# A change to a kernel

A Trainium2 kernel in Tile. Each change is traced through the code before it is run; then its result is given, and at the end why.

## The inputs

From the reference program:

~~~python
D_MODEL = 1024
BATCH = 1
SEQ = 512
DEPTH = 2
N_Q_HEADS = 8
N_KV_HEADS = 2
HEAD_DIM = 64
Q_GROUP = N_Q_HEADS // N_KV_HEADS
WINDOW = 128
BLOCK = 128
ROPE_THETA = 500000.0
ROT_DIM = HEAD_DIM // 4
ATTN_WIDTH = N_Q_HEADS * HEAD_DIM
KV_WIDTH = N_KV_HEADS * HEAD_DIM
NEG_INF = -1e30
CONV_WIDTH = D_MODEL // 2
CONV_K = 3
SSM_WIDTH = D_MODEL // 2
SSM_GROUP = 16
SSM_GROUPS = SSM_WIDTH // SSM_GROUP
SSM_STATE = 64
DT_MIN = 1e-3
DT_MAX = 1e-1
N_BRANCH = 3
GATE_WIDTH = N_BRANCH * D_MODEL
FFN_HIDDEN = -(-8 * D_MODEL // (3 * 256)) * 256
NORM_EPS = 1e-6
IN_SIZES = (ATTN_WIDTH, KV_WIDTH, KV_WIDTH, CONV_WIDTH, CONV_WIDTH, CONV_WIDTH, SSM_WIDTH, GATE_WIDTH)
IN_COLS = sum(IN_SIZES)
IN_SPLITS = tuple(int(v) for v in np.cumsum(IN_SIZES)[:-1])
kernel_name = "hybrid_gated_swa_conv_s5_block"
~~~

The reference program's inputs, by name, type and shape:

~~~text
x: float32 [1, 512, 1024]
norm_mix: float32 [2, 1024]
w_in: float32 [2, 1024, 5888]
b_gate: float32 [2, 3072]
attn_sinks: float32 [2, 8]
w_attn_o: float32 [2, 512, 1024]
conv_w: float32 [2, 3, 512]
w_conv_o: float32 [2, 512, 1024]
ssm_a_re: float32 [2, 32, 64]
ssm_a_im: float32 [2, 32, 64]
ssm_b_re: float32 [2, 32, 64, 16]
ssm_b_im: float32 [2, 32, 64, 16]
ssm_c_re: float32 [2, 32, 16, 64]
ssm_c_im: float32 [2, 32, 16, 64]
ssm_d: float32 [2, 512]
ssm_log_dt: float32 [2, 32]
w_ssm_glu: float32 [2, 512, 512]
w_ssm_o: float32 [2, 512, 1024]
w_mix_o: float32 [2, 1024, 1024]
norm_ffn: float32 [2, 1024]
w_ffn_in: float32 [2, 1024, 5632]
w_ffn_out: float32 [2, 2816, 1024]
norm_final: float32 [1024]
~~~

## The kernel

This version passes the check below. Parts that the changes do not touch are left out, as marked.

~~~python
from contextlib import ExitStack
import numpy as np
import concourse.bass as bass
import concourse.tile as tile
from concourse import mybir
from concourse._compat import with_exitstack
F32 = mybir.dt.float32
F32R = mybir.dt.float32r
I32 = mybir.dt.int32
AF = mybir.ActivationFunctionType
ALU = mybir.AluOpType
PSUM = bass.MemoryType.PSUM
P = 128
D = 1024
S = 512
DEPTH = 2
KT = D // P
NH = 8
NKV = 2
HD = 64
NB = S // P
ROT = 16
HALF = ROT // 2
THETA = 500000.0
CW = 512
GRP = 16
NSTATE = 64
TJ = 4
NCK = S // TJ
FFN = 2816
EPS = 1e-6
SSM_AT = [
# ... lines 33 to 37 left out
TAB_AT = [(0, 3), (20, 21)]
ATT_AT, ATT_LAG = (0, 1, 3, 5, 7), 4
FGROUPS = [(0, 6), (6, 12), (12, 18), (18, 22)]
NPLAIN = 5
NF = FFN // P
HS = S // 2
OFF_K, OFF_V, OFF_CB, OFF_CC, OFF_CX, OFF_U, OFF_G = 512, 640, 768, 1280, 1792, 2304, 2816
V_NM, V_NF, V_BG, V_CW, V_SD, V_SK, V_LEN = 0, 8, 16, 40, 52, 56, 64
V_FIN = DEPTH * V_LEN
V_ALL = V_FIN + 8
@with_exitstack
def hybrid_kernel(ctx, tc, xin, wst, wsp, vec, ssp, ssb, sbt, cst, out):
    nc = tc.nc
    V, A, T = nc.vector, nc.scalar, nc.tensor
    cp = ctx.enter_context(tc.tile_pool(name="cp", bufs=1))
    wp = ctx.enter_context(tc.tile_pool(name="wp", bufs=3))
    up = ctx.enter_context(tc.tile_pool(name="up", bufs=1))
    sp = ctx.enter_context(tc.tile_pool(name="sp", bufs=2))
    ps = ctx.enter_context(tc.tile_pool(name="ps", bufs=1, space=PSUM))
    dr = ctx.enter_context(tc.tile_pool(name="dr", bufs=1, space=bass.MemoryType.DRAM))
    NU2 = 62
    NHI, NLO, NRAW, AHEAD = 5, 5, 5, 2
    def u2(shape, dt=F32, name="u2"):
        return up.tile(shape, dt, tag="u2", bufs=NU2, name=name)
    def mmps(shape, name):
        return ps.tile(shape, F32, tag="mm", bufs=4, name=name)
    def auxps(shape, name):
        return ps.tile(shape, F32, tag="aux", bufs=4, name=name)
    def small(shape, name, dt=F32, bufs=2):
        return sp.tile(shape, dt, tag=name, bufs=bufs, name=name)
    vecs = cp.tile([P, V_ALL], F32, name="vecs")
    csts = cp.tile([P, 4 * P + NB * ROT + 2 * GRP], F32, name="csts")
    mask = csts[:, 0 : 3 * P]
    ident = csts[:, 3 * P : 4 * P]
    rope = csts[:, 4 * P : 4 * P + NB * ROT].rearrange("p (n two e) -> p n two e", n=NB, two=2)
    same_h = csts[:, 4 * P + NB * ROT :].rearrange("p (g h) -> p g h", g=2)
    ones = cp.tile([P, P], F32, name="ones")
    nc.gpsimd.memset(ones, 1.0)
    A.activation(small([P, 1], "warm"), ones[:, 0:1], AF.Square)
    pwarm = mmps([P, P], "pwarm")
    for _ in range(9):
        T.matmul(pwarm, ones, ones, start=True, stop=True)
    items = []
    def plan(*sizes):
        for n in sizes:
            items.append((plan.chunks, n))
            plan.chunks += 1
    plan.chunks = 0
    pairs = 0
    for l in range(DEPTH):
        plan(*[1024] * 22)
        for b in range(3):
            plan(*([1024] * KT + [S] * 12 if b == 2 else [1024] * 2 + [S, 1024] * 6 + [S] * 2))
        plan(*[1024] * KT)
        for f0, f1 in FGROUPS:
            for f in range(f0, f1):
                if f < NPLAIN:
                    plan(1024, 1024)
                else:
                    items.append((pairs, None))
                    pairs += 1
            per = 8 // (f1 - f0)
            plan(*[per * (f1 - f0) * P] * (8 // per))
    plan(1024)
    ready = []
    loaded = [0]
    raws = []
    def wraw(name="raw", dt=F32):
        return wp.tile([P, 1024], dt, tag="raw", bufs=NRAW, name=name)
    def whi(name="whi", dt=F32R):
        return wp.tile([P, 1024], dt, tag="whi", bufs=NHI, name=name)
    def wlo(name="wlo", dt=F32R):
        return wp.tile([P, 1024], dt, tag="wlo", bufs=NLO, name=name)
    def fetch_chunk(queue=nc.sync, parts=1):
        i, n = items[loaded[0]]
        loaded[0] += 1
        if n is None:
            r1, r2, r4 = wraw("r1"), wraw("r2"), u2([P, S], F32, "r4")
            queue.dma_start(r2, wsp[i, :, 1024:2048])
            queue.dma_start(r1, wsp[i, :, 0:1024])
            nc.gpsimd.dma_start(r2, wsp[i, :, 2048:3072], accum_op=ALU.add)
            queue.dma_start(r4, wsp[i, :, 2048 : 2048 + S])
            raws.append((r1, r2, r4))
            return None
        raw = wraw()
        n //= parts
        cuts = [slice(j * n, (j + 1) * n) for j in range(parts)]
        for c in cuts:
            dma = queue.dma_start(raw[:, c], wst[i, :, c])
        raws.append((raw, cuts))
        return dma
    def lo_of(lo, raw, hi):
        V.tensor_tensor(out=lo, in0=raw, in1=hi.bitcast(F32), op=ALU.subtract)
        return lo
    def item_steps():
        if not raws:
            fetch_chunk()
        got = raws.pop(0)
        if len(got) == 2:
            raw, cuts = got
            hi, lo = whi(), wlo()
            for c in cuts:
                A.copy(hi[:, c], raw[:, c])
                yield
                lo_of(lo[:, c], raw[:, c], hi[:, c])
                yield
            ready.append((hi, lo))
            return
        r1, r2, r4 = got
        a, b = slice(0, S), slice(S, 2 * S)
        h1 = whi("h1")
        A.copy(h1, r1)
        r3 = wraw("r3")
        V.tensor_tensor(out=r3[:, a], in0=r2[:, a], in1=r1[:, a], op=ALU.add)
        V.tensor_tensor(out=r3[:, b], in0=r3[:, a], in1=r1[:, b], op=ALU.add)
        yield
        h2 = whi("h2")
        A.copy(h2, r2)
        p1 = (h1, lo_of(wlo("l1"), r1, h1))
        yield
        h3 = whi("h3")
        A.copy(h3, r3)
        p2 = (h2, lo_of(wlo("l2"), r2, h2))
        yield
        h4 = u2([P, S], F32R, "h4")
        A.copy(h4, r4)
        p3 = (h3, lo_of(wlo("l3"), r3, h3))
        yield
        p4 = (h4, lo_of(u2([P, S], F32R, "l4"), r4, h4))
        part = lambda p, c: (p[0][:, c], p[1][:, c])
        ready.append(
            dict(a11=part(p1, a), a12=part(p1, b), s1=part(p2, a), s3=part(p2, b),
                 s2=part(p3, a), s4=part(p3, b), a22=part(p4, a))
        )
    def load_chunk():
        for _ in item_steps():
            pass
    def next_is_pair(n=0):
        i = loaded[0] - len(raws) + n
        return i < len(items) and items[i][1] is None
    def chunk():
        while len(ready) <= AHEAD and (raws or loaded[0] < len(items)) and not next_is_pair():
            load_chunk()
        if not ready:
            load_chunk()
        return ready.pop(0)
    def mm3(o, w, x, start, stop, more=False):
        (wh, wl), (xh, xl) = w, x
        for i, (a, b) in enumerate(((wh, xh), (wh, xl), (wl, xh))):
            T.matmul(o, a, b, start=start and i == 0, stop=stop and i == 2, skip_group_check=more)
    def gemm(o, w, kcols, xs):
        n = len(xs)
        for k in range(n):
            c = kcols(k)
            mm3(o, (w[0][:, c], w[1][:, c]), xs[k], k == 0, k == n - 1)
    def split(src, scale, shape=(P, S), hi=None, lo=None, on_v=False):
        if hi is None:
            hi, lo = u2(list(shape), F32R, "hi"), u2(list(shape), F32R, "lo")
        if scale is None:
            A.copy(hi, src)
            V.tensor_tensor(out=lo, in0=src, in1=hi.bitcast(F32), op=ALU.subtract)
        else:
            if on_v:
                V.tensor_scalar(out=hi, in0=src, scalar1=scale, scalar2=None, op0=ALU.mult)
            else:
                A.activation(hi, src, AF.Copy, scale=scale)
            V.scalar_tensor_tensor(
                out=lo, in0=src, scalar=scale, in1=hi.bitcast(F32), op0=ALU.mult, op1=ALU.subtract
            )
        return hi, lo
    def norm_accumulate(x, ssum, n=S):
        sq = u2([P, n], F32, "sq")
        A.activation(sq, x, AF.Square)
        if ssum is None:
            return sq
        V.tensor_tensor(out=ssum, in0=ssum, in1=sq, op=ALU.add)
        return ssum
    def norm_steps(ssum, got, n=NB, bank=auxps):
        pm = bank([P, n], "pm")
        parts = ssum if isinstance(ssum, list) else [ssum]
        for i in range(n):
            for j, part in enumerate(parts):
                T.matmul(
                    pm[:, i : i + 1], part[:, i * P : (i + 1) * P], ones[:, 0:1],
                    start=j == 0, stop=j == len(parts) - 1,
                )
        ms = small([P, n], "n_ms")
# ... lines 225 to 241 left out
        for i in range(n):
            T.transpose(pr[:, i * P : (i + 1) * P], y[:, i : i + 1].to_broadcast([P, P]), ident)
        got += [y, pr]
        yield
    def broadcast_of(pr, want_r2=False):
        rb = u2([P, S], F32, "rb")
        A.copy(rb, pr)
        r2 = None
        if want_r2:
            r2 = u2([P, S], F32, "r2")
            V.tensor_tensor(out=r2, in0=rb, in1=rb, op=ALU.mult)
        return rb, r2
    def vcol(l, base, i):
        return vecs[:, l * V_LEN + base + i : l * V_LEN + base + i + 1]
    def ts(out, in0, s1, s2, o0, o1=None):
        if s2 is None:
            V.tensor_scalar(out=out, in0=in0, scalar1=s1, scalar2=None, op0=o0)
        else:
            V.tensor_scalar(out=out, in0=in0, scalar1=s1, scalar2=s2, op0=o0, op1=o1)
        return out
    def tt(out, a, b, op):
        V.tensor_tensor(out=out, in0=a, in1=b, op=op)
        return out
    def stt(out, a, s, b, o0, o1):
        V.scalar_tensor_tensor(out=out, in0=a, scalar=s, in1=b, op0=o0, op1=o1)
        return out
    KC = lambda k: slice(k * P, (k + 1) * P)
    PARTS = [(g2, j) for g2 in range(2) for j in range(TJ)]
    def rows_of_part(g2, j):
        return slice((g2 * TJ + j) * GRP, (g2 * TJ + j + 1) * GRP)
    xt = [u2([P, S], F32, "x") for _ in range(KT)]
    fetch_chunk(nc.scalar, 2)
    for k in range(KT):
        nc.sync.dma_start(xt[k], xin[:, k])
        if k == 0:
            nc.sync.dma_start(vecs, vec)
        if k == 3:
            fetch_chunk()
    xg = []
    first = item_steps()
    with tc.manual_schedule(engines={mybir.EngineType.DVE, mybir.EngineType.Activation}):
        for k in range(KT):
            if k == 4:
                load_chunk()
                third = fetch_chunk()
            if k < 2:
                next(first)
            xg.append(split(xt[k], vcol(0, V_NM, k), on_v=k < 4))
            if k < 2:
                next(first)
            if k == 1:
                next(first, None)
    with tc.issue_after(third.ins):
        nc.sync.dma_start(csts, cst)
    def u_products(ssum):
        pus, got = [auxps([P, S], "pu") for _ in range(4)], []
        norm = norm_steps(ssum, got, bank=mmps)
        for kk in range(4):
            w = chunk()
            for k2 in range(2):
                k = 2 * kk + k2
                for o in range(4):
                    c = slice(k2 * S + o * P, k2 * S + (o + 1) * P)
                    mm3(pus[o], (w[0][:, c], w[1][:, c]), xg[k], k == 0, k == KT - 1)
                if k == 5:
                    next(norm)
        return pus, norm, got
    def u_evacuated(pus, norm, got):
        next(norm)
        rb, r2 = broadcast_of(got[1], True)
        uts = []
        for o in range(4):
            if o % 2 == 0:
                both = whi("uts", F32).rearrange("p (o q c) -> p o q c", o=2, q=4)
            u = u2([P, TJ, NCK], F32, "uperm")
            tt(
                u.rearrange("p j c -> p c j"), pus[o].rearrange("p (c j) -> p c j", j=TJ),
                rb.rearrange("p (c j) -> p c j", j=TJ), ALU.mult,
            )
            ut = both[:, o % 2]
            for g2, jr in PARTS:
                (nc.sync if o == 3 else nc.gpsimd).dma_start(ut[rows_of_part(g2, jr)], u[g2::2, TJ - 1 - jr])
            uts.append(ut)
        return uts, got[0], rb, r2
    def q_products(pq, ws, kks, ns):
        for kk in kks:
            for n in ns:
                for k in (2 * kk, 2 * kk + 1):
                    c = slice((k % 2) * S, (k % 2) * S + S)
                    mm3(
                        pq[n], [xg[k][i][:, n * P : (n + 1) * P] for i in range(2)],
                        [ws[kk][i][:, c] for i in range(2)], k == 0, k == KT - 1,
                    )
    def first_products(ssum):
        u = u_products(ssum)
        pq, ws = [mmps([P, S], "pqb") for _ in range(NB - 1)], [chunk()]
        q_products(pq, ws, [0], range(NB - 1))
        u = u_evacuated(*u)
        ws.append(chunk())
        q_products(pq, ws, [1], range(NB - 1))
        pq.append(mmps([P, S], "pqb"))
        q_products(pq, ws, [0, 1], [NB - 1])
        return u + ((pq, ws),)
    load_chunk()
    ssum = None
    for k in range(KT):
        ssum = norm_accumulate(xt[k], ssum)
    uts, rcol, rb, r2, qprod = first_products(ssum)
    NQ = 16
    LQ = DEPTH * NQ
    sspt = cp.tile([P, 3, LQ], F32, name="sspt")
    with tc.issue_after(third.ins):
        nc.sync.dma_start(sspt, ssp)
    hb = cp.tile([P, DEPTH, 24], F32, name="hb")
    sink8 = cp.tile([P, DEPTH, NH], F32, name="sink8")
    for l in range(DEPTH):
# ... lines 358 to 360 left out
    def tiny(dt=F32, shape=(P, LQ)):
        _n[0] += 1
        return cp.tile(list(shape), dt, name=f"ssm_c{_n[0]}")
    def tmp(dt=F32, shape=(P, LQ)):
        return sp.tile(list(shape), dt, tag="ssm_tmp", bufs=8, name="ssm_tmp")
    MAGIC = 12582912.0
    def round_of(x, factor):
        k = tmp()
        ts(k, x, factor, MAGIC, ALU.mult, ALU.add)
        k2 = tmp()
        ts(k2, k, MAGIC, None, ALU.subtract)
        return k2
    def exp_of(x0):
# ... lines 374 to 383 left out
        ei = sp.tile([P, LQ], I32, tag="ssm_ei", bufs=1, name="ssm_ei")
# ... lines 385 to 401 left out
        def poly(n0):
            cs = [(-1) ** i / fact[2 * i + n0] for i in range(7)]
            p = ts(tmp(), h2, cs[6], None, ALU.mult)
            for i in range(5, 0, -1):
                p = stt(tmp(), p, cs[i], h2, ALU.add, ALU.mult)
            return p, cs[0]
# ... lines 408 to 412 left out
    def double_angle(c, s):
        s2 = stt(tiny(), s, 2.0, c, ALU.mult, ALU.mult)
        t = tt(tmp(), s, s, ALU.mult)
        c2 = ts(tiny(), t, -2.0, 1.0, ALU.mult, ALU.add)
        return c2, s2
# ... lines 418 to 421 left out
    pw = cp.tile([P, 2, TJ + 1, LQ], F32, name="pw")
# ... lines 423 to 426 left out
    for lo_, hi_, by in ((2, 3, 1), (3, 5, 2)):
        n = hi_ - lo_
        dst = [pw[:, i, lo_:hi_] for i in range(2)]
        src = [pw[:, i, lo_ - by : hi_ - by] for i in range(2)]
        m = [pw[:, i, by : by + 1].to_broadcast([P, n, LQ]) for i in range(2)]
        t1 = sp.tile([P, 4, LQ], F32, tag="pw_t1", bufs=1, name="pw_t1")
        t2 = sp.tile([P, 4, LQ], F32, tag="pw_t2", bufs=1, name="pw_t2")
# ... lines 434 to 455 left out
    cph, sph = c1_, s1_
    r4 = er
    for _ in range(2):
        cph, sph = double_angle(cph, sph)
        r4 = tt(tiny(), r4, r4, ALU.mult)
    pf = cp.tile([P, 2, TJ, LQ], F32, name="pf")
    fb = [f.unsqueeze(1).to_broadcast([P, TJ, LQ]) for f in (f_re, f_im)]
    p1 = [pw[:, i, 1 : TJ + 1] for i in range(2)]
    t1 = sp.tile([P, TJ, LQ], F32, tag="pw_t1", bufs=1, name="pw_t1")
    t2 = sp.tile([P, TJ, LQ], F32, tag="pw_t2", bufs=1, name="pw_t2")
# ... lines 466 to 474 left out
    pfs = cp.tile([P, 2, P], F32, name="pfs")
    A.copy(pfs, pft)
    pfd = dr.tile([TJ, DEPTH, NQ, 2, 2, NSTATE], F32, name="pfd")
    nc.sync.dma_start(pfd.rearrange("j l q i g s -> (j l q) (i g s)"), pfs.rearrange("p i n -> p (i n)"))
    bd = cp.tile([P, 2, NQ, 2, GRP], F32, name="bd")
    nc.gpsimd.memset(bd, 0.0)
    kpad = cp.tile([P, 2, 2 * TJ - 1, GRP], F32, name="kpad")
    nc.gpsimd.memset(kpad, 0.0)
    def cplx(o_re, o_im, a, b, t1, t2):
        tt(t1, a[0], b[0], ALU.mult)
        tt(t2, a[1], b[1], ALU.mult)
        tt(o_re, t1, t2, ALU.subtract)
        tt(t1, a[0], b[1], ALU.mult)
        tt(t2, a[1], b[0], ALU.mult)
        tt(o_im, t1, t2, ALU.add)
    def cplx_apart(o, a, b, shape, neg_im=False):
        t = u2([P, 2] + shape[1:], F32, "apt")
        t1, t2 = t[:, 0], t[:, 1]
        for i in range(2):
            tt(t1, a[0], b[i], ALU.mult)
            tt(t2, a[1], b[1 - i], ALU.mult)
            for g2 in range(2):
                rows = slice(g2 * 64, g2 * 64 + 64)
                if i == 0:
                    tt(o[0][rows, :, g2], t1[rows], t2[rows], ALU.subtract)
                elif neg_im:
                    stt(o[1][rows, :, g2], t1[rows], -1.0, t2[rows], ALU.mult, ALU.subtract)
                else:
                    tt(o[1][rows, :, g2], t1[rows], t2[rows], ALU.add)
    def ssm_params(l, store):
        qs = slice(l * NQ, (l + 1) * NQ)
        b_c = wraw("b_c").rearrange("p (i q h) -> p i q h", i=4, q=NQ)
        with tc.issue_after(third.ins):
            nc.sync.dma_start(b_c, ssb[:, l])
        fb = [f[:, qs].unsqueeze(2).to_broadcast([P, NQ, GRP]) for f in (f_re, f_im)]
        cplx_apart([bd[:, 0], bd[:, 1]], [b_c[:, 0], b_c[:, 1]], fb, [P, NQ, GRP])
        store.append(b_c)
    def ssm_tables(l, half, store):
        nq = NQ // 2
        qs = slice(l * NQ + half * nq, l * NQ + (half + 1) * nq)
        tc_, tn_ = (wlo("tab", F32).rearrange("p (q c) -> p q c", q=nq) for _ in range(2))
        store.append((tc_, tn_))
        V.memset(tc_[:, :, 0:1], 1.0)
        V.memset(tn_[:, :, 0:1], 0.0)
        c, s = cph[:, qs], sph[:, qs]
        n = 1
        while n < NCK:
            t1 = u2([P, nq, NCK // 2], F32, "tabt")[:, :, :n]
            t2 = u2([P, nq, NCK // 2], F32, "tabt")[:, :, :n]
            ang = [v.unsqueeze(2).to_broadcast([P, nq, n]) for v in (c, s)]
            cplx(tc_[:, :, n : 2 * n], tn_[:, :, n : 2 * n], [tc_[:, :, :n], tn_[:, :, :n]], ang, t1, t2)
            n *= 2
            if n < NCK:
                s2, c2, t = small([P, nq], "ph_s"), small([P, nq], "ph_c"), small([P, nq], "ph_t")
                stt(s2, s, 2.0, c, ALU.mult, ALU.mult)
                tt(t, s, s, ALU.mult)
                ts(c2, t, -2.0, 1.0, ALU.mult, ALU.add)
                c, s = c2, s2
            if n == NCK // 2:
                yield
        yield
    def ssm_octet(l, o, ut, store, yso):
        b_c = store[0]
        bt, pt = u2([P, 2, 4, NSTATE], F32, "bt"), u2([P, 4, 2, NSTATE], F32, "pt")
        nc.sync.dma_start(bt, sbt[:, l, :, 4 * o : 4 * o + 4])
        for g2, j in PARTS:
            nc.sync.dma_start(
                pt[rows_of_part(g2, j)],
                pfd[j, l, 4 * o : 4 * o + 4, :, g2].unsqueeze(0).to_broadcast([GRP, 4, 2, NSTATE]),
            )
        qs = slice(4 * o, 4 * o + 4)
        q0 = l * NQ + 4 * o
        shape = [P, 4, TJ, GRP]
        apart = [P, 4, 2, TJ, GRP]
        flat = lambda x, q: x[:, q].rearrange("p g j h -> p (g j h)")
        def powers(j0):
            return [
                pw[:, i, j0 : j0 + TJ, q0 : q0 + 4].rearrange("p j q -> p q j").unsqueeze(3).to_broadcast(shape)
                for i in range(2)
            ]
        cl = [u2(apart, F32, "cl") for _ in range(2)]
        vt = [u2([P, 4, 2, NSTATE], F32, "vt") for _ in range(2)]
        for t in cl + vt:
            nc.gpsimd.memset(t, 0.0)
        cplx_apart(
            cl, [b_c[:, 2 + i, qs].unsqueeze(2).to_broadcast(shape) for i in range(2)], powers(0), shape, neg_im=True
        )
        yield
        cplx_apart(vt, [bt[:, i] for i in range(2)], [pt[:, :, i] for i in range(2)], [P, 4, NSTATE])
        yield
        pk = auxps([P, 2, TJ, GRP], "pk")
        for i in range(2):
            for q in range(4):
                T.matmul(
                    pk.rearrange("p g j h -> p (g j h)")[32 * q : 32 * q + 32],
                    bd[:, i, 4 * o + q].rearrange("p g h -> p (g h)"), flat(cl[i], q), start=i == 0, stop=i == 1,
                )
        stt(kpad[:, :, TJ - 1], same_h, vcol(l, V_SD, o), pk[:, :, 0], ALU.mult, ALU.add)
        A.copy(kpad[:, :, TJ:], pk[:, :, 1:])
        kd = dr.tile([2, GRP, 4, 2, (2 * TJ - 1) * GRP], F32, tag="kd", bufs=2, name="kd")
        nc.gpsimd.dma_start(
            kd.rearrange("g h q e n -> q (g h) (e n)"), kpad.rearrange("p g j h -> p (g j h)")
        )
        mt = u2([P, 4, 2, TJ * GRP], F32, "mt")
        for g2, jr in PARTS:
            nc.gpsimd.dma_start(
                mt[rows_of_part(g2, jr)],
                kd[g2, :, :, :, jr * GRP : (jr + TJ) * GRP],
            )
        yield
        pv = [auxps([P, 4, NCK], "pvv") for _ in range(2)]
        for i in range(2):
            for q in range(4):
                T.matmul(pv[i][:, q], vt[i][:, q].rearrange("p g s -> p (g s)"), ut[:, q], start=True, stop=True)
        tab = store[1 + o // 2]
        qt = slice((o % 2) * 4, (o % 2) * 4 + 4)
        tcs = [tab[i][:, qt] for i in range(2)]
        s4 = lambda name: u2([P, 4, NCK], F32, name)
        rt, w, t1, t2 = s4("s_r"), s4("s_w"), s4("s_t"), s4("s_t")
        A.copy(rt, r4[:, q0 : q0 + 4].unsqueeze(2).to_broadcast([P, 4, NCK]))
        V.memset(rt[:, :, 0:1], 0.0)
        z = [s4("s_z"), s4("s_z")]
        f2 = lambda x: x.rearrange("p q c -> p (q c)")
        for i in range(2):
            tt(t1, pv[i], tcs[0], ALU.mult)
            tt(t2, pv[1 - i], tcs[1], ALU.mult)
            tt(w, t1, t2, ALU.subtract if i else ALU.add)
            V.tensor_tensor_scan(
                out=f2(z[i]), data0=f2(rt), data1=f2(w), initial=0.0, op0=ALU.mult, op1=ALU.add
# ... lines 604 to 606 left out
        yield
        py = auxps([P, 4, NCK], "py")
        yj = u2([P, 4, NCK], F32, "yj")
        for q in range(4):
            T.matmul(py[:, q], mt[:, q].rearrange("p g n -> p (g n)"), ut[:, q], start=True, stop=False)
            for i in range(2):
                T.matmul(
                    py[:, q, 1:NCK], flat(cl[i], q), xs[i][:, q, 0 : NCK - 1], start=False, stop=(i == 1),
                )
        A.copy(yj, py)
        yd = u2([P, S], F32, "yd")
        for g2, j in PARTS:
            nc.gpsimd.dma_start(yd[g2::2, j * NCK : (j + 1) * NCK], yj[rows_of_part(g2, j)])
        yield
        y2 = u2([P, S], F32, "y2")
        A.activation(y2, yd, AF.Square)
        ts(y2, y2, 0.044715, 1.0, ALU.mult, ALU.add)
        tt(y2, y2, yd, ALU.mult)
        A.activation(y2, y2, AF.Tanh, scale=float(np.sqrt(2.0 / np.pi)))
        stt(yd, y2, 1.0, yd, ALU.add, ALU.mult)
        yield
        yso[o] = (yd, split(yd, 0.5))
        yield
    def ssm_layer(l, uts, yso):
        store = []
        ssm_params(l, store)
        yield
        octets = [ssm_octet(l, o, uts[o], store, yso) for o in range(4)]
        tabs = [ssm_tables(l, half, store) for half in range(2)]
        for t in range(max(SSM_AT[3]) + 1):
            for half in range(2):
                if t in TAB_AT[half]:
                    next(tabs[half])
            for o in range(4):
                if t in SSM_AT[o]:
                    next(octets[o])
            yield
    def turn(t_, n, nh):
# ... lines 645 to 656 left out
    def q_rows(n, pq):
        q = u2([P, NH, HD], F32, "qr")
        A.activation(q, pq.rearrange("p (h d) -> p h d", d=HD), AF.Copy, scale=rcol[:, n : n + 1])
        return turn(q, n, NH)
    def kv_rows(n, pkv, vs):
        k_ = u2([P, 2 * NKV, HD], F32, "kr")
        r = rcol[:, n : n + 1]
        kin = pkv[:, 0:P].rearrange("p (h d) -> p h d", d=HD)
        for dup in range(2):
            A.activation(k_.rearrange("p (h two) d -> p h two d", two=2)[:, :, dup], kin, AF.Copy, scale=r)
        A.activation(vs[:, n], pkv[:, P : 2 * P], AF.Copy, scale=r)
        return turn(k_, n, 2 * NKV)
    def attention(l, n, qkf, vs, kt, ot):
        pq = auxps([P, 4, P], "pq")
        for j in range(4):
            T.transpose(pq[:, j], qkf[0][:, j * P : (j + 1) * P], ident)
        qt = split(pq, None, shape=(P, 4, P))
        pk = auxps([P, NKV, P], "pkt")
        for j in range(NKV):
            T.transpose(pk[:, j], qkf[1][:, j * P : (j + 1) * P], ident)
        toks = slice(n * P, (n + 1) * P)
        ko = slice((n % 2) * P, (n % 2) * P + P)
        split(pk, None, hi=kt[0][:, :, ko], lo=kt[1][:, :, ko])
        keys = slice(0, P) if n == 0 else slice(0, 2 * P)
        msk = mask[:, (n % 2) * P : (n % 2) * P + 256]
        yield
        def scores(k):
# ... lines 684 to 708 left out
            for h in range(4):
                s_ = st[h // 2][:, h % 2, keys]
                A.activation(s_, s_, AF.Exp, scale=0.125, bias=nm[:, h : h + 1], accum_out=rs[:, h : h + 1])
            tt(rs, rs, es, ALU.add)
            V.reciprocal(rs, rs)
            for h in range(4):
                s_ = st[h // 2][:, h % 2, keys]
                A.activation(s_, s_, AF.Copy, scale=rs[:, h : h + 1])
            return st
        def turned(st):
            pts = []
            for kb in range(1 if n == 0 else 2):
                pT = auxps([P, 4, P], "pT")
                for h in range(4):
                    T.transpose(pT[:, h], st[h // 2][:, h % 2, kb * P : (kb + 1) * P], ident)
                pt = u2([P, 4, P], F32, "pt")
                A.copy(pt, pT)
                pts.append(pt)
            return pts
        def values(k, pts):
            po = auxps([P, 2, P], "po")
            for kb, pt in enumerate(pts):
                v = vs[:, n if kb == n % 2 else n - 1, k * HD : (k + 1) * HD]
                for par in range(2):
                    T.matmul(
                        po[64 * par : 64 * par + 64], v, pt[:, 2 * par : 2 * par + 2],
                        start=kb == 0, stop=kb == len(pts) - 1,
                    )
            for j in range(2):
                split(po[:, j], None, hi=ot[2 * k + j][0][:, toks], lo=ot[2 * k + j][1][:, toks])
        st0 = scores(0)
        yield
# ... lines 741 to 748 left out
    for l in range(DEPTH):
        if l > 0:
            uts, rcol, rb, r2, qprod = first_products(ssum)
        yso = [None] * 4
        side = [ssm_layer(l, uts, yso)]
        def aside():
            for g in list(side):
                if next(g, "end") == "end":
                    side.remove(g)
        def run(units):
            for _ in units:
                aside()
        pq, ws = qprod
        for kk in (2, 3):
            ws.append(chunk())
            q_products(pq, ws, [kk], range(NB))
            for _ in range(2):
                aside()
        qrs = [q_rows(n, pq[n]) for n in range(NB)]
        wkv = [chunk(), chunk()]
        vs = u2([P, NB, P], F32, "vs")
        kt = [t[:, i] for t in [wraw("kt", F32R).rearrange("p (i v n) -> p i v n", i=2, v=NKV)] for i in range(2)]
        ot = [(u2([P, S], F32R, "oth"), u2([P, S], F32R, "otl")) for _ in range(4)]
        blocks = []
        for n in range(NB):
            pkv = auxps([P, 256], "pkv")
            for k in range(KT):
                c = slice((k % 4) * 256, (k % 4) * 256 + 256)
                mm3(
                    pkv, [xg[k][i][:, n * P : (n + 1) * P] for i in range(2)],
                    [wkv[k // 4][i][:, c] for i in range(2)], k == 0, k == KT - 1,
                )
            blocks.append(attention(l, n, [qrs[n], kv_rows(n, pkv, vs)], vs, kt, ot))
        def attention_layer():
            for t in range(3 * ATT_LAG + ATT_AT[-1] + 1):
                for n in range(NB):
                    if t - ATT_LAG * n in ATT_AT:
                        next(blocks[n])
                yield
        cv = []
        def conv_units():
            for m in range(4):
# ... lines 791 to 798 left out
                z = u2([P, S], F32, "cz")
                tt(z, pc[0], r2, ALU.mult)
                tt(z, pc[1], z, ALU.mult)
                y = u2([P, S], F32, "cy")
                A.activation(y, z, AF.Copy, scale=vcol(l, V_CW, 2 * 4 + m))
                stt(y[:, 1:], z[:, : S - 1], vcol(l, V_CW, 4 + m), y[:, 1:], ALU.mult, ALU.add)
                stt(y[:, 2:], z[:, : S - 2], vcol(l, V_CW, m), y[:, 2:], ALU.mult, ALU.add)
# ... lines 806 to 811 left out
        def gate(b, m):
            pg = mmps([P, S], "pg")
            gemm(pg, chunk(), KC, xg)
            g = u2([P, S], F32, "g")
            tt(g, pg, rb, ALU.mult)
            A.activation(g, g, AF.Tanh, scale=0.5, bias=hb[:, l, b * 8 + m : b * 8 + m + 1])
            return g
        def project(b, m, op, g):
            py = mmps([P, S], "py")
            gemm(py, chunk(), KC, op)
            if merged[m] is None:
                merged[m] = u2([P, S], F32, "merged")
                stt(merged[m], g, 1.0, py, ALU.add, ALU.mult)
                return
            gv, pv = g, py
            if b == 2:
                gv = g.rearrange("p (c j) -> p c j", j=TJ)
                pv = py.rearrange("p (j c) -> p c j", j=TJ)
            stt(gv, gv, 1.0, pv, ALU.add, ALU.mult)
            tt(merged[m], merged[m], g, ALU.add)
            if b == 2:
                mg[m] = split(merged[m], 0.5)
        def branch_units(b, op):
            before = None
            for m in range(KT + 1):
                g = gate(b, m) if m < KT else None
                if before is not None:
                    project(b, m - 1, op, before)
                    yield
                before = g
        g2 = []
        def gate_units():
            for m in range(KT):
                g2.append(gate(2, m))
                yield
# ... lines 847 to 864 left out
        for m in range(KT):
# ... lines 866 to 868 left out
            xo = u2([P, S], F32, "xres")
            nc.sync.dma_start(xo, (xin if l == 0 else xspill)[:, m])
            tt(xo, xo, px, ALU.add)
            xres.append(xo)
# ... lines 873 to 877 left out
        if not last_layer:
            xspill = dr.tile([P, KT, S], F32, name="xspill")
        xg, ssum = [], None
        ops = []
        def halves_steps():
            for j in range(KT // 2):
# ... lines 884 to 894 left out
                first = u2([P, 2, HS], F32R, "b11")
                A.copy(first[:, 0], b11)
                tt(first[:, 1], b11, first[:, 0].bitcast(F32), ALU.subtract)
                parts = []
                for t in (h2.rearrange("p (a c) -> p a c", a=2), t12, t34):
                    hi, lo = split(t, None, shape=(P, 2, HS))
                    parts += [(hi[:, i], lo[:, i]) for i in range(2)]
                    yield
                b21_, b22_, t1, t2, t3, t4 = parts
                ops.append(dict(b11=(first[:, 0], first[:, 1]), b21=b21_, b22=b22_, t1=t1, t2=t2, t3=t3, t4=t4))
                yield
        def hidden(ga, ub, hid):
            tt(ga, ga, ub, ALU.mult)
            hid.append(split(ga, None))
        def plain_tile(f, hid):
            pg, pu = mmps([P, S], "pfg"), mmps([P, S], "pfu")
            for p_ in (pg, pu):
                w = chunk()
                gemm(p_, w, KC, xg2)
                if f == 0:
                    next(norm2)
                yield
            if f == 0:
                nonlocal_rb.append(broadcast_of(rs_[1])[0])
            r = nonlocal_rb[0]
            ga, ub = u2([P, S], F32, "ga"), u2([P, S], F32, "ub")
            tt(ga, pg, r, ALU.mult)
            A.activation(ga, ga, AF.Silu)
            tt(ub, pu, r, ALU.mult)
            hidden(ga, ub, hid)
            yield
        def pair_tile(hid, beside):
            if not ready:
                load_chunk()
            w = ready.pop(0)
            pb, pc, pd = mmps([P, HS], "pb"), mmps([P, HS], "pc"), auxps([P, 2, HS], "pd")
            ga, ub = u2([P, 2, HS], F32, "ga"), u2([P, 2, HS], F32, "ub")
            def product(o, a, b, start=True):
                n = len(ops)
                for k in range(n):
                    c = KC(k)
                    mm3(o, (w[a][0][:, c], w[a][1][:, c]), ops[k][b], start and k == 0, k == n - 1, more=not start)
                for g in list(beside):
                    if next(g, "end") == "end":
                        beside.remove(g)
            product(pb, "a11", "b11")
            A.copy(ga[:, 0], pb)
            product(pd[:, 0], "a12", "b21")
            product(pd[:, 1], "s1", "t1")
            A.copy(ub[:, 1], pd[:, 1])
            product(pb, "s2", "t2", start=False)
            A.copy(ga[:, 1], pb)
            product(pc, "a22", "t4")
            A.copy(ub[:, 0], pc)
            product(pd[:, 1], "s4", "b22", start=False)
            product(pb, "s3", "t3", start=False)
            def evacuated():
                flat = lambda x: x.rearrange("p a c -> p (a c)")
                tt(ga, ga, pd, ALU.add)
                A.activation(ga, ga, AF.Silu)
                yield
                stt(ub, pb.unsqueeze(1).to_broadcast([P, 2, HS]), -1.0, ub, ALU.mult, ALU.subtract)
                yield
                hidden(flat(ga), flat(ub), hid)
                yield
            return evacuated()
        nonlocal_rb = []
        beside = []
        for gi, (f0, f1) in enumerate(FGROUPS):
            hid = []
            for f in range(f0, f1):
                if f < NPLAIN:
                    for _ in plain_tile(f, hid):
                        if f == 0 and nonlocal_rb:
                            rb2 = nonlocal_rb[0]
                            prep = halves_steps()
                        elif f > 0:
                            for _ in range(3):
                                next(prep, None)
                    continue
                if f == NPLAIN:
                    for _ in prep:
                        pass
                if not ready:
                    load_chunk()
                if next_is_pair() and f + 1 < f1:
                    beside.append(item_steps())
                ev = pair_tile(hid, beside)
                for g in beside:
                    for _ in g:
                        pass
                beside = [ev]
            for g in beside:
                for _ in g:
                    pass
            beside = []
            nk = f1 - f0
            last = gi == len(FGROUPS) - 1
            per = 8 // nk
            wos = []
            def ffn_out(m, toks, ssum):
# ... lines 996 to 1002 left out
                tt(xm, xm, px, ALU.add)
                if not last:
                    return None
                if not last_layer:
                    nc.sync.dma_start(xspill[:, m], xm)
                    xg.append(split(xm, vcol(l + 1, V_NM, m)))
                if last_layer and toks.start and m == 0:
                    return [ssum, norm_accumulate(xm, None, toks.stop - toks.start)]
                return norm_accumulate(xm, ssum, toks.stop - toks.start)
            if not (last and last_layer):
                for m in range(KT):
                    if m % per == 0:
# ... lines 1015 to 1023 left out
            def outputs(toks, r, on_v):
                pr = r[1]
                rb = u2([P, S // 2], F32, "rbo")
                A.copy(rb, pr)
                for m in list(range(2 * on_v, KT, 2)) + list(range(0, 2 * on_v, 2)):
                    y = u2([P, 2, S // 2], F32, "yout")
                    for j in range(2):
                        g = vecs[:, V_FIN + m + j : V_FIN + m + j + 1]
                        if m < 2 * on_v:
                            stt(y[:, j], xres[m + j][:, toks], g, pr, ALU.mult, ALU.mult)
                        else:
                            A.activation(y[:, j], xres[m + j][:, toks], AF.Copy, scale=g)
                            nc.gpsimd.tensor_tensor(out=y[:, j], in0=y[:, j], in1=rb, op=ALU.mult)
                    nc.sync.dma_start(out[:, m : m + 2, toks], y)
            norm0 = norm_steps(ssum, rs_[0], NB // 2)
            ssum = None
# ... lines 1040 to 1049 left out
def _perm():
    o = np.arange(4)[:, None, None]
    h = np.arange(GRP)[None, :, None]
    g = np.arange(8)[None, None, :]
    return ((8 * o + g) * GRP + h).reshape(-1)
def _pkc(w, c0, c1):
    k = w.shape[0] // P
    return w[:, c0:c1].reshape(k, P, c1 - c0).transpose(1, 0, 2).reshape(P, -1)
def _tiles(i, l, f):
    w = i["w_ffn_in"][l]
    return [_pkc(w, c + f * P, c + (f + 1) * P) for c in (0, FFN)]
def _pairs(i):
    st = np.zeros((DEPTH * (NF - NPLAIN), P, 3072), np.float32)
    for n in range(st.shape[0]):
        g, u = _tiles(i, n // (NF - NPLAIN), NPLAIN + n % (NF - NPLAIN))
        (a11, a12), (a21, a22) = ((w[:, :S], w[:, S:]) for w in (g, u))
        st[n] = np.concatenate([a11, a12, a21, a11, a22, a21], 1)
    return st
# ... lines 1068 to 1097 left out
        for f0, f1 in FGROUPS:
# ... lines 1099 to 1109 left out
def _layout(i):
# ... lines 1111 to 1144 left out
    own, before = (np.where(ok, 0.0, -8e30).astype(np.float32) for ok in (kj <= q, kj > q))
# ... lines 1146 to 1150 left out
    same = np.tile(np.eye(2 * GRP, dtype=np.float32), (4, 1))
    a["cst"] = np.concatenate([mask, np.eye(P, dtype=np.float32), rope, same], 1)
    return a
def kernel(**inputs):
# ... lines 1155 to 1158 left out
    args = [
        nc.dram_tensor(n, arrays[n].shape, F32, kind="ExternalInput").ap()
        for n in ("xin", "wst", "wsp", "vec", "ssp", "ssb", "sbt", "cst")
    ]
    args.append(nc.dram_tensor("out", (P, KT, S), F32, kind="ExternalOutput").ap())
# ... lines 1164 to 1169 left out
~~~

## The check

Each version is built for the chip and then run in the instruction-level simulator with its race detector on. The run must end, and the outputs must be finite and agree with the reference within bounds. A version can fail by a data race, a semaphore race, a deadlock, NaN or inf, wrong values, a read of memory that it has not written, or a refusal by the build. The simulator fills memory that was never written with NaN and refuses most reads of bytes that still belong to an earlier tile. Tile gives a tile its slot at its first write; tiles of one tag take their slots in the order in which the code first writes them, while other ready work may be reordered; a deadlock over slots is found when the kernel is built.

## Change 1, to the kernel above

~~~diff
--- before.py
+++ after.py
@@ -55,8 +55,9 @@
     sp = ctx.enter_context(tc.tile_pool(name="sp", bufs=2))
     ps = ctx.enter_context(tc.tile_pool(name="ps", bufs=1, space=PSUM))
     dr = ctx.enter_context(tc.tile_pool(name="dr", bufs=1, space=bass.MemoryType.DRAM))
-    NU2 = 62
-    NHI, NLO, NRAW, AHEAD = 5, 5, 5, 2
+    NU2 = 60
+    NHI, NLO, NRAW = 6, 5, 5
+    EARLY, AHEAD, FETCHED = 6, 48, 2
     def u2(shape, dt=F32, name="u2"):
         return up.tile(shape, dt, tag="u2", bufs=NU2, name=name)
     def mmps(shape, name):
@@ -112,12 +113,17 @@
         i, n = items[loaded[0]]
         loaded[0] += 1
         if n is None:
-            r1, r2, r4 = wraw("r1"), wraw("r2"), u2([P, S], F32, "r4")
-            queue.dma_start(r2, wsp[i, :, 1024:2048])
-            queue.dma_start(r1, wsp[i, :, 0:1024])
+            r1, r2, h4 = wraw("r1"), wraw("r2"), u2([P, S], F32R, "h4")
+            nc.sync.dma_start(r2, wsp[i, :, 1024:2048])
+            nc.gpsimd.dma_start(h4, wsp[i, :, 2048 : 2048 + S])
             nc.gpsimd.dma_start(r2, wsp[i, :, 2048:3072], accum_op=ALU.add)
-            queue.dma_start(r4, wsp[i, :, 2048 : 2048 + S])
-            raws.append((r1, r2, r4))
+            nc.sync.dma_start(r1, wsp[i, :, 0:1024])
+            raws.append((i, r1, r2, h4))
+            return None
+        if loaded[0] > EARLY:
+            hi = whi()
+            nc.gpsimd.dma_start(hi[:, :n], wst[i, :, :n])
+            raws.append((i, n, hi))
             return None
         raw = wraw()
         n //= parts
@@ -129,10 +135,17 @@
     def lo_of(lo, raw, hi):
         V.tensor_tensor(out=lo, in0=raw, in1=hi.bitcast(F32), op=ALU.subtract)
         return lo
+    def rest_of(lo, hi, src):
+        A.activation(lo, hi.bitcast(F32), AF.Copy, scale=-1.0)
+        nc.gpsimd.dma_start(lo, src, accum_op=ALU.add)
+        return lo
+    fetched = [0]
     def item_steps():
         if not raws:
             fetch_chunk()
         got = raws.pop(0)
+        while sum(1 + (len(x) > 3) for x in raws) < fetched[0] and loaded[0] < len(items):
+            fetch_chunk()
         if len(got) == 2:
             raw, cuts = got
             hi, lo = whi(), wlo()
@@ -141,14 +154,24 @@
                 yield
                 lo_of(lo[:, c], raw[:, c], hi[:, c])
                 yield
-            ready.append((hi, lo))
+            ready.append((cuts[-1].stop * 3 // P, (hi, lo)))
             return
-        r1, r2, r4 = got
+        if len(got) == 3:
+            i, n, hi = got
+            lo = wlo()
+            rest_of(lo[:, :n], hi[:, :n], wst[i, :, :n])
+            ready.append((n * 3 // P, (hi, lo)))
+            yield
+            return
+        i, r1, r2, h4 = got
         a, b = slice(0, S), slice(S, 2 * S)
+        p4 = (h4, rest_of(u2([P, S], F32R, "l4"), h4, wsp[i, :, 2048 : 2048 + S]))
+        yield
         h1 = whi("h1")
         A.copy(h1, r1)
         r3 = wraw("r3")
         V.tensor_tensor(out=r3[:, a], in0=r2[:, a], in1=r1[:, a], op=ALU.add)
+        yield
         V.tensor_tensor(out=r3[:, b], in0=r3[:, a], in1=r1[:, b], op=ALU.add)
         yield
         h2 = whi("h2")
@@ -159,28 +182,32 @@
         A.copy(h3, r3)
         p2 = (h2, lo_of(wlo("l2"), r2, h2))
         yield
-        h4 = u2([P, S], F32R, "h4")
-        A.copy(h4, r4)
         p3 = (h3, lo_of(wlo("l3"), r3, h3))
-        yield
-        p4 = (h4, lo_of(u2([P, S], F32R, "l4"), r4, h4))
         part = lambda p, c: (p[0][:, c], p[1][:, c])
-        ready.append(
+        ready.append((44,
             dict(a11=part(p1, a), a12=part(p1, b), s1=part(p2, a), s3=part(p2, b),
                  s2=part(p3, a), s4=part(p3, b), a22=part(p4, a))
-        )
+        ))
+        yield
     def load_chunk():
         for _ in item_steps():
             pass
-    def next_is_pair(n=0):
-        i = loaded[0] - len(raws) + n
-        return i < len(items) and items[i][1] is None
+    feeding = []
+    def feed(steps=1000):
+        while steps and sum(n for n, _ in ready) < AHEAD and (feeding or raws or loaded[0] < len(items)):
+            if not feeding:
+                feeding.append(item_steps())
+            if next(feeding[0], "end") == "end":
+                feeding.pop()
+            steps -= 1
+    def take():
+        while not ready:
+            feed(1)
+        return ready.pop(0)[1]
     def chunk():
-        while len(ready) <= AHEAD and (raws or loaded[0] < len(items)) and not next_is_pair():
-            load_chunk()
-        if not ready:
-            load_chunk()
-        return ready.pop(0)
+        w = take()
+        feed()
+        return w
     def mm3(o, w, x, start, stop, more=False):
         (wh, wl), (xh, xl) = w, x
         for i, (a, b) in enumerate(((wh, xh), (wh, xl), (wl, xh))):
@@ -312,7 +339,7 @@
         uts = []
         for o in range(4):
             if o % 2 == 0:
-                both = whi("uts", F32).rearrange("p (o q c) -> p o q c", o=2, q=4)
+                both = wraw("uts").rearrange("p (o q c) -> p o q c", o=2, q=4)
             u = u2([P, TJ, NCK], F32, "uperm")
             tt(
                 u.rearrange("p j c -> p c j"), pus[o].rearrange("p (c j) -> p c j", j=TJ),
@@ -320,7 +347,7 @@
             )
             ut = both[:, o % 2]
             for g2, jr in PARTS:
-                (nc.sync if o == 3 else nc.gpsimd).dma_start(ut[rows_of_part(g2, jr)], u[g2::2, TJ - 1 - jr])
+                nc.sync.dma_start(ut[rows_of_part(g2, jr)], u[g2::2, TJ - 1 - jr])
             uts.append(ut)
         return uts, got[0], rb, r2
     def q_products(pq, ws, kks, ns):
@@ -342,7 +369,7 @@
         pq.append(mmps([P, S], "pqb"))
         q_products(pq, ws, [0, 1], [NB - 1])
         return u + ((pq, ws),)
-    load_chunk()
+    fetched[0] = FETCHED
     ssum = None
     for k in range(KT):
         ssum = norm_accumulate(xt[k], ssum)
@@ -512,7 +539,7 @@
     def ssm_tables(l, half, store):
         nq = NQ // 2
         qs = slice(l * NQ + half * nq, l * NQ + (half + 1) * nq)
-        tc_, tn_ = (wlo("tab", F32).rearrange("p (q c) -> p q c", q=nq) for _ in range(2))
+        tc_, tn_ = (wraw("tab").rearrange("p (q c) -> p q c", q=nq) for _ in range(2))
         store.append((tc_, tn_))
         V.memset(tc_[:, :, 0:1], 1.0)
         V.memset(tn_[:, :, 0:1], 0.0)
@@ -572,12 +599,12 @@
         stt(kpad[:, :, TJ - 1], same_h, vcol(l, V_SD, o), pk[:, :, 0], ALU.mult, ALU.add)
         A.copy(kpad[:, :, TJ:], pk[:, :, 1:])
         kd = dr.tile([2, GRP, 4, 2, (2 * TJ - 1) * GRP], F32, tag="kd", bufs=2, name="kd")
-        nc.gpsimd.dma_start(
+        nc.sync.dma_start(
             kd.rearrange("g h q e n -> q (g h) (e n)"), kpad.rearrange("p g j h -> p (g j h)")
         )
         mt = u2([P, 4, 2, TJ * GRP], F32, "mt")
         for g2, jr in PARTS:
-            nc.gpsimd.dma_start(
+            nc.sync.dma_start(
                 mt[rows_of_part(g2, jr)],
                 kd[g2, :, :, :, jr * GRP : (jr + TJ) * GRP],
             )
@@ -616,7 +643,7 @@
         A.copy(yj, py)
         yd = u2([P, S], F32, "yd")
         for g2, j in PARTS:
-            nc.gpsimd.dma_start(yd[g2::2, j * NCK : (j + 1) * NCK], yj[rows_of_part(g2, j)])
+            nc.sync.dma_start(yd[g2::2, j * NCK : (j + 1) * NCK], yj[rows_of_part(g2, j)])
         yield
         y2 = u2([P, S], F32, "y2")
         A.activation(y2, yd, AF.Square)
@@ -767,7 +794,7 @@
         qrs = [q_rows(n, pq[n]) for n in range(NB)]
         wkv = [chunk(), chunk()]
         vs = u2([P, NB, P], F32, "vs")
-        kt = [t[:, i] for t in [wraw("kt", F32R).rearrange("p (i v n) -> p i v n", i=2, v=NKV)] for i in range(2)]
+        kt = [u2([P, NKV, 2 * P], F32R, f"kt{i}") for i in range(2)]
         ot = [(u2([P, S], F32R, "oth"), u2([P, S], F32R, "otl")) for _ in range(4)]
         blocks = []
         for n in range(NB):
@@ -924,9 +951,7 @@
             hidden(ga, ub, hid)
             yield
         def pair_tile(hid, beside):
-            if not ready:
-                load_chunk()
-            w = ready.pop(0)
+            w = take()
             pb, pc, pd = mmps([P, HS], "pb"), mmps([P, HS], "pc"), auxps([P, 2, HS], "pd")
             ga, ub = u2([P, 2, HS], F32, "ga"), u2([P, 2, HS], F32, "ub")
             def product(o, a, b, start=True):
@@ -937,6 +962,7 @@
                 for g in list(beside):
                     if next(g, "end") == "end":
                         beside.remove(g)
+                feed(2)
             product(pb, "a11", "b11")
             A.copy(ga[:, 0], pb)
             product(pd[:, 0], "a12", "b21")
@@ -975,10 +1001,6 @@
                 if f == NPLAIN:
                     for _ in prep:
                         pass
-                if not ready:
-                    load_chunk()
-                if next_is_pair() and f + 1 < f1:
-                    beside.append(item_steps())
                 ev = pair_tile(hid, beside)
                 for g in beside:
                     for _ in g:
~~~

### Trace

1. The diff in order:
   - Constants: `u2` 62→60 slots, `whi` 5→6, `AHEAD` 2→48; `EARLY`, `FETCHED=2` are new.
   - `fetch_chunk`: a pair DMAs `h4` straight into F32R `u2`, with no `r4`; after six items a chunk DMAs into F32R `whi`.
   - `rest_of`: `lo = -hi` on ScalarE, then an accumulating DMA of the source.
   - `item_steps`: refills `raws` up to `fetched[0]`; the yields move and `ready` carries costs.
   - `feed`/`take`/`chunk` replace the old look-ahead.
   - `uts` moves from `whi` to `raw`, `tab` from `wlo` to `raw`, `kt` from `raw` to two `u2` tiles.
   - DMAs of `ut`, `kd`, `mt`, `yd` go to sync.
   - `pair_tile` uses `take()` and `feed(2)` per product; the driver's own prefetch goes.

2. Space. A `u2` tile of [128,512] F32 is 2048 bytes per partition, a `whi` tile 4096. The change is -2×2048 + 4096 = 0 bytes. `kt{i}` is [P,2,256] = 2048 bytes, equal to a `u2` slot. Space is unchanged.

3. Are the new DMAs legal? `nc.gpsimd.dma_start(hi[:, :n], wst[i, :, :n])` goes F32→F32R. The Trainium skill's DMA page says a float32r destination always casts and that a cast needs SWDGE; the queue is gpsimd. `accum_op=ALU.add` needs SWDGE too, and is on gpsimd. The skill does not say whether one DMA may do both, nor does it forbid it; this stays a residual risk. Sync now carries only plain F32 copies.

4. Is the value right? `hi` is the rounded weight, `lo = -hi` is exact in F32R, and adding `src` gives w - hi, the same remainder that `lo_of` formed. For a pair, `h4` reads columns 2048:2560, as `r4` did, and `l4` uses the same slice. `r2` is still loaded on sync and then accumulated from 2048:3072; both writes are to one tile, so Tile orders them. `lo` likewise: ScalarE write, then an accumulate that reads and writes it, then matmuls. The skill warns of other accesses beside an accumulate; here the only earlier writer is the ScalarE instruction, and Tile orders the matmuls after the DMA.

5. Unwritten columns: an S chunk has n=512, so only [:512] of `hi` and `lo` is written. `gemm` with four operands reads `KC(0..3)`, which is 0:512. Out chunks have 768 columns for six tiles. These fit.

6. Start-up by hand. Items 0 and 1 are fetched; `first` pops 0, and with two cuts its five `next` calls finish it. `load_chunk` pops 1 with `fetched[0]=0`. `third` is item 2: `loaded[0]`=3 is not above 6, so a DMA is still returned for `third.ins`. The removed `load_chunk()` is replaced when the first `chunk()` takes 0: ready is 24, so item 2 is converted and 3, 4 are fetched. Costs are 1024·3//128 = 24, so ready returns to 48.

7. Does `whi` with six slots lock during q? Item 6 is fetched before item 4 is converted. When `ws[1]` (item 5) is taken: 4, 5 in use, 6, 7 ready, 8, 9 fetched, six in all. Item 10 is fetched at the next take, after the code that finishes with `ws[0]` and `ws[1]`. `wkv` behaves the same: 8..13. `wlo` has four of five.

8. S chunks cost 12, so four may be ready. With one in use and two fetched that is seven `hi` tiles for six slots. The seventh waits for the taken chunk's matmuls, which need only their own `hi` and `lo`. It waits, but closes no cycle.

9. Raw slots in the SSM: `uts` 2, `b_c` 1, first tables 2, second tables 2: seven for five. The second tables are written at t=20, 21. Is there a cycle? They need two slots. Octets 0 and 1 give back the first `uts` tile and the first two tables, and slots come from a free pool, so the second `uts` tile (needed by octets 2 and 3) need not be the one returned. The times in `SSM_AT` are left out, so whether octets 0 and 1 are finished ahead of t=20 is not visible; nothing printed makes them depend on the second tables. Pair tiles come to `raw` only in the FFN, after these uses in the same layer.

10. Pairs in a middle group: on taking B0, B1 is ready (44 < 48), so B2 is begun and B3 fetched. Raw order is B2's r1, r2, then B1's r3, B3's r1, r2, B2's r3. B1's last `lo` tile waits for B0's products; B0 does not wait for it. `whi` holds B0 and B1, and B2's `h1` waits for B0's. `wlo` holds at most five, the rest waiting on products in order. All waits point at older matmuls.

11. Group 0's boundary: popping the first pair fetches two out chunks into `whi` before `h1..h3`. With items c8, c9 in use that is four, then h1, h2 make six; `h3` waits for c8, consumed by plain tile 4, which needs nothing from the pair.

12. `u2` at f=3: xres 8, operands for the split product 28, rb 1, hid 6, `h4` 1, plus `xg2` taken as 16 (its making is unseen): 60. Can `ga` then never get a slot? Plain tile 4's two gemms need only weights and the other two of four `mm` banks, no `u2` tile. They can run, and free `xg2`. Not a lock. In later groups: 8+28+12 hid+7 for `h4`/`l4`+2 = 57.

13. The branch phase's `u2` peak, with `kt` added and two slots fewer, rests partly on left-out lines and cannot be totalled. `kt` dies with the attention blocks.

14. Moved queues: `kd` is a DRAM tile tracked by Tile; its sync write and sync reads are ordered by semaphores, not by the queue. The tail: `feed` stops when `loaded[0]` reaches `len(items)` and `feeding` is empty; `take` loops while `ready` is empty.

15. Weighing: no certain fault appears. The most plausible failure would be a slot lock in `u2` or `raw`, second a refusal of the cast-and-accumulate DMA. The riskiest new access is the accumulate into `lo`, closed by `A.activation(lo, hi.bitcast(F32), AF.Copy, scale=-1.0)` writing the same columns first. The forecast is a pass.

Verdict before the run: it passes the check (chance of passing: 74 in 100).

### Result

The version passed the check.

## Why change 1 passed

A near version deadlocked:

~~~text
DeadlockException: Deadlock detected!
Tile ph_s_8050 (needed by I-8053, InstTensorScalarPtr from kernel.py::291) is waiting for a slot of tag 'ph_s' (without tag= or offset=, a tile's tag is its name) of pool 'sp' (bufs=2); all of that tag's slots are held by ph_s_8022, ph_s_8036.
Tile ph_c_8051 (needed by I-8055, InstTensorScalarPtr from kernel.py::285) is waiting for a slot of tag 'ph_c' (without tag= or offset=, a tile's tag is its name) of pool 'sp' (bufs=2); all of that tag's slots are held by ph_c_8023, ph_c_8037.
[cut]
~~~

From that version to this one:

~~~diff
--- before.py
+++ after.py
@@ -142,7 +142,9 @@
     fetched = [0]
     def item_steps():
-        while len(raws) <= fetched[0] and loaded[0] < len(items):
+        if not raws:
             fetch_chunk()
         got = raws.pop(0)
+        while sum(1 + (len(x) > 3) for x in raws) < fetched[0] and loaded[0] < len(items):
+            fetch_chunk()
         if len(got) == 2:
             raw, cuts = got
~~~

The easiest place to break is the five-slot `raw` tag during the pair tiles. A pair needs `r1`, `r2` and later `r3`, and both instructions writing `r3` read `r1`; the first also reads `r2`.

Here `sum(1 + (len(x) > 3) for x in raws) < fetched[0]` counts a waiting pair as 2, so with `FETCHED` 2 only one pair lies ahead. In the middle of a group the first writes run B1's `r3`, B3's `r2` and `r1`, B2's `r3`. B1's `r1`, `r2`, `r3` and B2's two tiles fill exactly five slots, and B1's conversions then free theirs.

The near version's `while len(raws) <= fetched[0]` counted a pair as 1. It fetched two further pairs before converting one: six `r1`/`r2` tiles in front of that pair's `r3`. The sixth waits for a slot that only work through `r3` can free, and `r3` comes behind it in the tag. For plain chunks both loops leave two waiting.

The message names only `ph_s` and `ph_c`. Likely these are victims: they are read in the `cplx` calls that fill `tab`, which also takes `raw` slots. The cut part would have to confirm that. The rule of first writes in tag order comes from the check's text; the counts come from the code.

The trace in hindsight. The forecast was right. Step 10 decided it: its `raw` order is right except that within each pair the code first writes `r2`, then `r1`, but it never counts the five slots or names the line that weighs a pair as 2. It closes on older matmuls, whereas `raw` slots are freed by the copies, adds and subtractions that read them.

Step 14 is false: "`feed` stops when `loaded[0]` reaches `len(items)` and `feeding` is empty"; `raws` must be empty too.

Step 15 names the accumulate into `lo` as riskiest; the near run points to slots, which it had ranked as the likeliest failure.

Steps 9, 12 and 13 rested on left-out lines. The pass settles their slot doubts for this build, and step 3's: the checker accepts cast with accumulate; on a chip, not run.

To carry over. When a prefetch loop counts items that take different numbers of slots of one tag, list the tag's first writes in order and check that a tile needed to free the older ones does not stand behind a prefetch that overfills the tag.
